# A change to a kernel

A Trainium2 kernel in Tile. Each change is traced through the code before it is run; then its result is given, and at the end why.

## The inputs

From the reference program:

~~~python
D_MODEL = 1024
BATCH = 1
SEQ = 1024
DEPTH = 1
GRID_W = 64
CTX_LEN = 256
EPS = 1e-6
RG_WIDTH = D_MODEL
RG_BLOCKS = 16
RG_BLOCK = RG_WIDTH // RG_BLOCKS
RG_C = 8.0
CONV_W = 4
CONV_PAD_LEFT = 2
ML_WIDTH = D_MODEL
ML_HEADS = 4
ML_HEAD_DIM = ML_WIDTH // ML_HEADS
ML_QKV_BLOCK = 4
ML_CHUNK = 64
N_IN = 2 * RG_WIDTH + 2 * ML_WIDTH + 2 * D_MODEL
D_FF = int(math.ceil(8 * D_MODEL / 3 / 256)) * 256
kernel_name = "hybrid_rglru_mlstm_dit_block"
~~~

The reference program's inputs, by name, type and shape:

~~~text
x: float32 [1, 1024, 1024]
c: float32 [1, 1024]
ctx: float32 [1, 256, 1024]
c_ctx: float32 [1024]
w_mod: float32 [1, 1024, 6144]
b_mod: float32 [1, 6144]
norm1_g: float32 [1, 1024]
norm2_g: float32 [1, 1024]
w_in: float32 [1, 1024, 6144]
rg_conv_w: float32 [1, 4, 1024]
rg_conv_b: float32 [1, 1024]
rg_wa: float32 [1, 2, 16, 64, 64]
rg_ba: float32 [1, 2, 1024]
rg_wx: float32 [1, 2, 16, 64, 64]
rg_bx: float32 [1, 2, 1024]
rg_lambda: float32 [1, 2, 1024]
ml_conv_w: float32 [1, 4, 1024]
ml_conv_b: float32 [1, 1024]
ml_wq: float32 [1, 256, 4, 4]
ml_wk: float32 [1, 256, 4, 4]
ml_wv: float32 [1, 256, 4, 4]
ml_wi: float32 [1, 2, 3072, 4]
ml_bi: float32 [1, 2, 4]
ml_wf: float32 [1, 2, 3072, 4]
ml_bf: float32 [1, 2, 4]
ml_norm_g: float32 [1, 1024]
ml_skip: float32 [1, 1024]
w_branch_rg: float32 [1, 1024, 1024]
w_branch_ml: float32 [1, 1024, 1024]
w_out: float32 [1, 1024, 1024]
w_ffn_in: float32 [1, 1024, 5632]
w_ffn_out: float32 [1, 2816, 1024]
final_norm_g: float32 [1024]
~~~

## The kernel

This version passes the check below. Parts that the changes do not touch are left out, as marked.

~~~python
from contextlib import ExitStack
import concourse.bass as bass
import concourse.tile as tile
from concourse import mybir
from concourse._compat import with_exitstack
F32 = mybir.dt.float32
F32R = mybir.dt.float32r
AF = mybir.ActivationFunctionType
ALU = mybir.AluOpType
PSUM = bass.MemoryType.PSUM
DRAM = bass.MemoryType.DRAM
D = 1024
T = 1024
TC = 256
KT = 8
EPS = 1e-6
NFF = 22
LP = 1284
XL = 1287
LAT = 259
NH = 4
NEG = -1e30
AHEAD = 3
EARLY = 8
KEEP = 4
ENG4 = {mybir.EngineType.PE, mybir.EngineType.Activation, mybir.EngineType.DVE, mybir.EngineType.Pool}
VEC = {}
# ... lines 28 to 32 left out
NVEC = _o
@with_exitstack
def hybrid_block(ctx, tc, xT, ctxT, vec, gbias, wmod, win, wbr, wbm, wo, wfi, wfo, qkvt, wif, rgw,
                 ident_d, masks_d, sel_d, gsel_d, outT, dbg=None):
    nc = tc.nc
    def pool(name, bufs=1, space=None):
        kw = {} if space is None else {"space": space}
        if space is not DRAM:
            kw["reuse_waits"] = "tile"
        return tc.tile_pool(name=name, bufs=bufs, **kw)
# ... lines 43 to 46 left out
    vt = cp.tile([128, NVEC], F32, name="vt")
    nc.sync.dma_start(vt, vec)
    def V(name, i=0, n=1):
        o = VEC[name][0] + i
        return vt[:, o:o + n]
    ident = cp.tile([128, 128], F32, name="ident")
    sel = cp.tile([128, 2], F32, name="sel")
    ones = cp.tile([128, 128], F32, name="ones")
    nc.gpsimd.memset(ones, 1.0)
    modc = cp.tile([128, 48, 2], F32, name="modc")
    a1 = cp.tile([128, KT, 2], F32, name="a1")
    a2 = cp.tile([128, KT], F32, name="a2")
    g1q = cp.tile([128, KT], F32, name="g1q")
    g2h = cp.tile([128, KT], F32, name="g2h")
    s2 = cp.tile([128, KT, 32], F32, name="s2")
    sp = cp.tile([128, 16], F32, name="sp")
    nsp = cp.tile([128, 16], F32, name="nsp")
    skh = cp.tile([128, KT], F32, name="skh")
    s_xm = dp.tile([KT, 128, LP], F32, name="s_xm")
    s_G = dp.tile([128, KT, 128], F32, name="s_G")
    s_v = dp.tile([KT, 128, 10, 128], F32, name="s_v")
    s_y = dp.tile([2, KT, 128, T], F32, name="s_y")
    s_g = dp.tile([2, KT, 128, T], F32, name="s_g")
    s_xs = dp.tile([KT, 128, T], F32, name="s_xs")
    s_h = dp.tile([NFF, 128, T], F32, name="s_h")
    s_e = dp.tile([EARLY, 2, 128, 512], F32, name="s_e")
    s_row = dp.tile([2, 2, 10, NH, 128], F32, name="s_row")
    def load_split(src, pl=None, tag="w", bufs=2, late=False):
        pl = wp if pl is None else pl
        r = wp.tile([128, KT, 128], F32, tag="wr", name="wr", bufs=3)
        nc.sync.dma_start(r, src)
        h = pl.tile([128, KT, 128], F32R, tag=tag + "h", name="wh", bufs=bufs)
        nc.gpsimd.tensor_scalar(h, r, 1.0, 0.0, op0=ALU.mult, op1=ALU.add)
        l = pl.tile([128, KT, 128], F32R, tag=tag + "l", name="wl", bufs=bufs)
        def low():
            nc.vector.tensor_tensor(l, r, h.bitcast(F32), op=ALU.subtract)
        if late:
            return h, l, low, r
        low()
        return h, l
    def gemm(w, movs, ks=range(KT), k0=0, k1=KT - 1):
        wh, wl = w[:2]
        for k in ks:
            f, e = k == k0, k == k1
            for o, h, l in movs:
                nc.tensor.matmul(o, lhsT=wh[:, k], rhs=h(k), start=f, stop=False)
            for o, h, l in movs:
                nc.tensor.matmul(o, lhsT=wh[:, k], rhs=l(k), start=False, stop=False)
            for o, h, l in movs:
                nc.tensor.matmul(o, lhsT=wl[:, k], rhs=h(k), start=False, stop=e)
    def at(h, k, sl):
        return h[k][:, sl] if isinstance(h, list) else h[:, k, sl]
    sls = [slice(0, 512), slice(512, 1024)]
    def halves(ps, h, l):
        return [(ps[:, t], (lambda k, t=t: at(h, k, sls[t])), (lambda k, t=t: at(l, k, sls[t]))) for t in range(2)]
    def act_pool():
        return (ap.tile([128, KT, T], F32R, tag="ah", name="ah"), ap.tile([128, KT, T], F32R, tag="al", name="al"))
    def rstd_cols(pool_, v, n, tag):
        P = v.shape[0]
        y = pool_.tile([P, n], F32, tag=tag + "y", name="ry")
        u = pool_.tile([P, n], F32, tag=tag + "u", name="ru")
        nc.scalar.activation(u, v, AF.Sqrt)
        nc.vector.reciprocal(y, u)
        nc.vector.tensor_tensor(u, y, y, op=ALU.mult)
        nc.vector.tensor_tensor(u, u, v, op=ALU.mult)
        nc.vector.tensor_scalar(u, u, -0.5, 1.5, op0=ALU.mult, op1=ALU.add)
        nc.vector.tensor_tensor(y, y, u, op=ALU.mult)
        return y
    def rms_cols(pool_, pc, acc, n):
        for c in range(n):
            nc.tensor.matmul(pc[:, c:c + 1], lhsT=acc[:, c * 128:(c + 1) * 128], rhs=ones[:, 0:1], start=True, stop=True)
        v = pool_.tile([128, n], F32, tag="rmsv", name="rmsv")
        nc.vector.tensor_scalar(v, pc[:, 0:n], 1.0 / D, EPS, op0=ALU.mult, op1=ALU.add)
        return rstd_cols(pool_, v, n, "rms")
    def bcast_col(pool_, y, out):
        dg = pool_.tile([128, 128], F32, tag="dg", name="dg", bufs=4)
        nc.vector.tensor_scalar(dg, ident, y, None, op0=ALU.mult)
        nc.tensor.matmul(out, lhsT=ones, rhs=dg, start=True, stop=True)
    def rms_bcast(pool_, pp, ctag, acc, n, outs):
        y = rms_cols(pool_, pp.tile([128, 512], F32, tag=ctag, name="prms"), acc, n)
        for c in range(n):
            bcast_col(pool_, y[:, c:c + 1], outs(c))
    def log1p_exp_neg(pool_, ab, tag):
        P, n = ab.shape
        d = pool_.tile([P, n], F32, tag=tag + "d", name="lpd")
        l = pool_.tile([P, n], F32, tag=tag + "l", name="lpl")
        z = pool_.tile([P, n], F32, tag=tag + "z", name="lpz")
        nc.scalar.activation(ab, ab, AF.Exp, scale=-1.0)
# ... lines 135 to 144 left out
    def modulate(pool_, x_k, m, a, sh, rb, h, l, tag, n):
        tmp = pool_.tile([128, n], F32, tag=tag, name="mtmp", bufs=2)
        nc.vector.scalar_tensor_tensor(tmp, x_k, a, rb, op0=ALU.mult, op1=ALU.mult)
        nc.scalar.activation(h, tmp, AF.Identity, bias=sh)
        nc.vector.scalar_tensor_tensor(l, tmp, sh, h.bitcast(F32), op0=ALU.add, op1=ALU.subtract)
    def conv(y, X, cw, cb, m):
        nc.vector.tensor_scalar(y, X[:, 0:LP], V(cw, m), V(cb, m), op0=ALU.mult, op1=ALU.add)
        for j in range(1, 4):
            nc.vector.scalar_tensor_tensor(y, X[:, j:j + LP], V(cw, 8 * j + m), y, op0=ALU.mult, op1=ALU.add)
    def conv_pads(X):
        nc.gpsimd.memset(X[:, 0:2], 0.0)
        nc.gpsimd.memset(X[:, 258:261], 0.0)
        nc.gpsimd.memset(X[:, 1285:1287], 0.0)
    uh, ul = act_pool()
    midp = tc.tile_pool(name="mid", bufs=1)
    mid = midp.__enter__()
    cols = mid.tile([128, 3, 128], F32, name="cols")
    decs = mid.tile([128, 128], F32, name="decs")
    ucp = tc.tile_pool(name="uc", bufs=1)
    uc = ucp.__enter__()
    ch = uc.tile([128, KT, TC], F32R, name="ch")
    cl = uc.tile([128, KT, TC], F32R, name="cl")
    wfp = tc.tile_pool(name="wf", bufs=1, side="right", reuse_waits="tile")
    wf_ = wfp.__enter__()
    with pool("p1g", bufs=2, space=PSUM) as pg_, pool("p1s", bufs=3, space=PSUM) as ps_, \
            pool("p1p", bufs=1, space=PSUM) as pc_:
        xpp = tc.tile_pool(name="xp", bufs=3, reuse_waits="tile")
        xp = xpp.__enter__()
        def new_x():
            X = xp.tile([128, XL], F32, tag="X", name="X")
            conv_pads(X)
            return X
        def put_latent(X, pg):
            Xv = X[:, 261:1285].rearrange("p (w r) -> p w r", r=16)
            for t in range(2):
                nc.scalar.activation(Xv[:, :, 8 * t:8 * t + 8], pg[:, t].rearrange("p (r w) -> p w r", r=8), AF.Copy)
        with pool("p0") as p0:
            nc.sync.dma_start(sel, sel_d)
            nc.sync.dma_start(ident, ident_d)
            t = p0.tile([128, 16], F32, name="sil")
            nc.scalar.activation(t, V("cc", 0, 16), AF.Tanh, scale=0.5)
            nc.vector.scalar_tensor_tensor(t, t, 1.0, V("cc", 0, 16), op0=ALU.add, op1=ALU.mult)
            nc.gpsimd.memset(s2, 0.0)
            nc.vector.tensor_scalar(s2[:, :, 0:2], t.rearrange("p (a b) -> p a b", b=2), 0.5, None, op0=ALU.mult)
            lam = V("lam", 0, 16)
            ab = p0.tile([128, 16], F32, name="lamab")
            nc.scalar.activation(ab, lam, AF.Abs)
            log1p_exp_neg(p0, ab, "lam")
            nc.vector.tensor_scalar(sp, lam, -1.0, 0.0, op0=ALU.mult, op1=ALU.max)
            nc.vector.tensor_tensor(sp, sp, ab, op=ALU.add)
            nc.vector.tensor_scalar(sp, sp, 8.0, None, op0=ALU.mult)
            nc.vector.tensor_scalar(nsp, sp, -1.0, None, op0=ALU.mult)
            nc.vector.tensor_scalar(skh, V("skip", 0, 8), 0.5, None, op0=ALU.mult)
            x_sb, c_sb = {}, {}
            def load_mod(*idx):
                for i in idx:
                    wms[i] = p0.tile([128, KT, 128], F32, tag="wm", name="wm", bufs=4)
                    nc.sync.dma_start(wms[i], wmod[i])
            def load_x(k):
                x_sb[k] = p0.tile([128, T], F32, tag="x", name="x", bufs=5)
                nc.sync.dma_start(x_sb[k], xT[:, k])
            def load_c():
                for j in range(2):
                    t_ = p0.tile([128, KT, 128], F32, tag="wm", name="wm", bufs=4).rearrange("p (a b) c -> p a (b c)", b=2)
                    nc.sync.dma_start(t_, ctxT[:, 4 * j:4 * j + 4])
                    for k in range(4):
                        c_sb[4 * j + k] = t_[:, k]
            accl = [p0.tile([128, T], F32, name=f"accl{i}") for i in range(2)]
            accc = p0.tile([128, TC], F32, name="accc")
            rb = p0.tile([128, T], F32, name="rb")
            shw = p0.tile([128, 2], F32, name="shw")
            wms = {}
            load_mod(8, 9)
            load_x(0)
            wfirst = [load_split(win[16], wf_, "f", late=True)]
            load_x(1)
            wfirst.append(load_split(win[17], wf_, "f", late=True))
            load_mod(10, 11)
            for k in (2, 3, 4):
                load_x(k)
            psms = {}
            def mod_a(*idx):
                psb = ps_.tile([128, 512], F32, tag="s", name="psmod")
                for i, ix in enumerate(idx):
                    r = wms[ix]
                    for k in range(KT):
                        q = k % 4
                        nc.tensor.matmul(psb[32 * q:32 * q + 32, 128 * i:128 * i + 128], lhsT=s2[:, k], rhs=r[:, k],
                                         start=k < 4, stop=k >= 4, tile_position=(0, 32 * q))
                mo = p0.tile([128, 512], F32, tag="mo", name="mo", bufs=2)
                nc.scalar.activation(mo[:, 0:128 * len(idx)], psb[:, 0:128 * len(idx)], AF.Copy)
                psms[idx] = mo
            def mod_b(*idx):
                mo, n, i0 = psms[idx], len(idx), idx[0]
                psm = ps_.tile([128, 512], F32, tag="s", name="psm")
                for i in range(n):
                    nc.tensor.matmul(psm[:, 2 * i:2 * i + 2], lhsT=mo[:, 128 * i:128 * i + 128], rhs=sel, start=True, stop=True)
                nc.vector.tensor_tensor(modc[:, i0:i0 + n], psm[:, 0:2 * n].rearrange("p (k c) -> p k c", c=2),
                                        V("b_mod", i0, n).unsqueeze(2).to_broadcast([128, n, 2]), op=ALU.add)
                if i0 >= 8:
                    k = i0 - 8
                    nc.vector.scalar_tensor_tensor(a1[:, k:k + n], modc[:, i0:i0 + n], 1.0,
                                                   V("n1g", k, n).unsqueeze(2).to_broadcast([128, n, 2]), op0=ALU.add, op1=ALU.mult)
            def ctx_sums():
                for k in range(KT):
                    if k == 0:
                        nc.scalar.activation(accc, c_sb[0], AF.Square)
                    else:
                        sq = p0.tile([128, TC], F32, tag="sqc", name="sqc", bufs=2)
                        nc.scalar.activation(sq, c_sb[k], AF.Square)
                        nc.gpsimd.tensor_tensor(accc, accc, sq, op=ALU.add)
            KB = (5, 6, 7, 0, 1, 2, 3, 4)
            def part(k, ms):
                for m in ms:
                    gemm(wfirst[m], halves(pgs[m], uh, ul), [k], *((0, 7) if m < 2 else (KB[0], KB[-1])))
            def unnormed(k):
                x_, h, l = x_sb[k], uh[:, k], ul[:, k]
                nc.scalar.activation(h, x_, AF.Copy, scale=a1[:, k, 0:1])
                sq = accl[k] if k < 2 else p0.tile([128, T], F32, tag="sq", name="sq", bufs=1)
                nc.scalar.activation(sq, x_, AF.Square)
                nc.vector.scalar_tensor_tensor(l, x_, a1[:, k, 0:1], h.bitcast(F32), op0=ALU.mult, op1=ALU.subtract)
                if k >= 2:
                    j = 0 if k in (2, 4, 6) else 1
                    (nc.vector if j else nc.gpsimd).tensor_tensor(accl[j], accl[j], sq, op=ALU.add)
            def normed(k):
                nc.vector.scalar_tensor_tensor(x_sb[k], x_sb[k], a1[:, k, 0:1], rb, op0=ALU.mult, op1=ALU.mult)
                nc.scalar.activation(uh[:, k], x_sb[k], AF.Identity, bias=modc[:, k, 0:1])
            def normed_low(k):
                h, l = uh[:, k].bitcast(F32), ul[:, k]
                nc.vector.scalar_tensor_tensor(l, x_sb[k], modc[:, k, 0:1], h, op0=ALU.add, op1=ALU.subtract)
            with tc.manual_schedule(engines=ENG4):
                pgs = [pg_.tile([128, 2, 512], F32, tag="g", name="pg") for _ in range(2)]
                mod_a(8, 9)
                mod_b(8, 9)
                unnormed(0)
                wfirst[0][2]()
                unnormed(1)
                wfirst[1][2]()
                load_mod(12, 13)
                mod_a(10, 11)
                part(0, (0, 1))
                mod_b(10, 11)
                load_x(5)
                load_x(6)
                unnormed(2)
                unnormed(3)
                part(1, (0, 1))
                load_mod(14, 15)
                mod_a(12, 13)
                load_x(7)
                part(2, (0, 1))
                mod_b(12, 13)
                unnormed(4)
                load_mod(4, 5)
                unnormed(5)
                part(3, (0, 1))
                mod_a(14, 15)
                load_mod(6, 7)
                part(4, (0, 1))
                mod_b(14, 15)
                unnormed(6)
                wfirst.append(load_split(win[18], late=True))
                load_mod(0, 1, 2, 3)
                unnormed(7)
                load_x(0)
                load_x(1)
                part(5, (0, 1))
                wfirst.append(load_split(win[19], late=True))
                mod_a(4, 5, 6, 7)
                part(6, (0, 1))
                mod_b(4, 5, 6, 7)
                load_c()
                nc.vector.tensor_tensor(accl[1], accl[1], accl[0], op=ALU.add)
                yr = rms_cols(p0, pc_.tile([128, 512], F32, tag="c", name="prms"), accl[1], 8)
                part(7, (0, 1))
                mod_a(0, 1, 2, 3)
                rbl = [ps_.tile([128, 512], F32, tag="s", name="rbl") for _ in range(2)]
                for j in range(2):
                    for c in range(4):
                        bcast_col(p0, yr[:, 4 * j + c:4 * j + c + 1], rbl[j][:, c * 128:c * 128 + 128])
                    nc.scalar.activation(rb[:, sls[j]], rbl[j], AF.Copy)
                mod_b(0, 1, 2, 3)
                psh = ps_.tile([128, 512], F32, tag="s", name="psh")
                for m in range(2):
                    for kk in range(KT):
                        nc.tensor.matmul(psh[:, m:m + 1], lhsT=wfirst[m][3][:, kk], rhs=modc[:, kk, 0:1], start=kk == 0, stop=kk == KT - 1)
                nc.vector.tensor_copy(shw, psh[:, 0:2])
                normed(5)
                wfirst[2][2]()
                normed(6)
                normed_low(5)
                load_x(2)
                normed_low(6)
                load_x(3)
                xs01 = [new_x() for _ in range(2)]
                for m in range(2):
                    put_latent(xs01[m], pgs[m])
                for m in range(2):
                    pgs.append(pg_.tile([128, 2, 512], F32, tag="g", name="pg"))
                wfirst[3][2]()
                normed(7)
                for i, k in enumerate(KB):
                    if i + 3 < KT:
                        normed(KB[i + 3])
                    if i + 2 < KT:
                        normed_low(KB[i + 2])
                    if i == 0:
                        load_x(4)
                    if i == 1:
                        ctx_sums()
                    part(k, (2, 3))
                    if i == 3:
                        yc = rms_cols(p0, pc_.tile([128, 512], F32, tag="c", name="prms"), accc, 2)
                    if i == 6:
                        rbc = ps_.tile([128, 512], F32, tag="s", name="rbc")
                        for c in range(2):
                            bcast_col(p0, yc[:, c:c + 1], rbc[:, c * 128:c * 128 + 128])
                    if i in (1, 3):
                        m = (i - 1) // 2
                        X = xs01[m]
                        xv = X[:, 261:1285].rearrange("p (w r) -> p w r", r=16)
                        nc.gpsimd.tensor_tensor(xv, xv, rb.rearrange("p (r w) -> p w r", r=16), op=ALU.mult)
                    if i in (5, 6):
                        m = i - 5
                        X = xs01[m]
                        nc.scalar.activation(X[:, 261:1285], X[:, 261:1285], AF.Identity, bias=shw[:, m:m + 1])
                for k in range(KT):
                    z, h, l = c_sb[k], ch[:, k], cl[:, k]
                    a, sh = a1[:, k, 1:2], modc[:, k, 1:2]
                    nc.vector.tensor_tensor(z, z, rbc[:, 0:TC], op=ALU.mult)
                    nc.scalar.activation(h, z, AF.Identity, scale=a, bias=sh)
                for k in range(KT):
                    z, h, l = c_sb[k], ch[:, k], cl[:, k]
                    a, sh = a1[:, k, 1:2], modc[:, k, 1:2]
                    nc.vector.tensor_scalar(z, z, a, sh, op0=ALU.mult, op1=ALU.add)
                    (nc.gpsimd if k % 3 == 2 else nc.vector).tensor_tensor(l, z, h.bitcast(F32), op=ALU.subtract)
            pgs = pgs[2:]
        with pool("p1") as p1:
            qvp = tc.tile_pool(name="qv", bufs=1, side="right", reuse_waits="tile")
            qv = qvp.__enter__()
            qk = qv.tile([128, 3, KT, 128], F32, name="qk")
            wi = qv.tile([128, 3, KT, 32], F32, name="wi")
            G = qv.tile([128, KT, 128], F32, name="G")
            wv = p1.tile([128, KT, 128], F32, name="wv")
            M = p1.tile([128, KT, 2, 32], F32, name="M")
            gacc = p1.tile([128, LP], F32, name="gacc")
            gs = p1.tile([128, 16], F32, name="gsel")
            gb = p1.tile([128, 2], F32, name="gb")
# ... lines 393 to 398 left out
            def small_mats():
                nc.vector.tensor_scalar(wi[:, 1], wi[:, 1], 1.0 / 16.0, None, op0=ALU.mult)
                for m in range(KT):
                    ps = ps_.tile([128, 512], F32, tag="s", name="psG")
                    nc.tensor.matmul(ps[:, 0:128], lhsT=qk[:, 0, m], rhs=qk[:, 1, m], start=True, stop=True)
                    nc.tensor.matmul(ps[:, 128:160], lhsT=qk[:, 0, m], rhs=wi[:, 0, m], start=True, stop=False)
                    nc.tensor.matmul(ps[:, 128:160], lhsT=qk[:, 1, m], rhs=wi[:, 1, m], start=False, stop=True)
                    nc.tensor.matmul(ps[:, 160:192], lhsT=qk[:, 2, m], rhs=wi[:, 2, m], start=True, stop=True)
                    nc.vector.tensor_copy(G[:, m], ps[:, 0:128])
                    nc.vector.tensor_scalar(M[:, m, 0], ps[:, 128:160], 0.5, None, op0=ALU.mult)
                    nc.vector.tensor_copy(M[:, m, 1], ps[:, 160:192])
            pcs = []
            def latent(m):
                wfirst.append(load_split(win[16 + m]))
                pgs.append(pg_.tile([128, 2, 512], F32, tag="g", name="pg"))
                gemm(wfirst[m], halves(pgs[-1], uh, ul))
            def context(m):
                pcs.append(pc_.tile([128, 512], F32, tag="c", name="pc"))
                gemm(wfirst[m], [(pcs[-1][:, 0:TC], lambda k: ch[:, k], lambda k: cl[:, k])])
            small_mats()
            nc.gpsimd.dma_start(s_G, G)
            qvp.__exit__(None, None, None)
            for m in range(KT):
                if m < 2:
                    X = xs01[m]
                else:
                    X = new_x()
# ... lines 426 to 434 left out
                y = p1.tile([128, LP], F32, tag="cy", name="cy", bufs=1)
                conv(y, X, "mlcw", "mlcb", m)
                xm = p1.tile([128, LP], F32, tag="xm", name="xm", bufs=3)
# ... lines 438 to 440 left out
                vs = p1.tile([128, 10, 128], F32, tag="vs", name="vs", bufs=2)
                for c0 in (0, 4, 8):
                    n = min(4, 10 - c0)
                    pv = ps_.tile([128, 512], F32, tag="s", name="pv")
# ... lines 445 to 452 left out
                else:
                    for a, b in ((0, 512), (512, 1024), (1024, LP)):
                        ps = ps_.tile([128, 512], F32, tag="s", name="pgt")
# ... lines 456 to 463 left out
            def tok(c):
                return c * 128 + (0 if c < 2 else LAT - 256)
            rwp = tc.tile_pool(name="rows", bufs=1, side="right", reuse_waits="tile")
            rw_ = rwp.__enter__()
            def rt(nm, n=128):
                return rw_.tile([128, n], F32, name=nm)
            pgr = ps_.tile([128, 512], F32, tag="s", name="pgr")
            for c in range(10):
                nc.tensor.matmul(pgr[:, 16 * c:16 * c + 16], lhsT=gacc[:, tok(c):tok(c) + 128], rhs=gs, start=True, stop=True)
            gcol = rw_.tile([128, 2, 2, 64], F32, name="gcol")
# ... lines 474 to 477 left out
            pr = ps_.tile([128, 512], F32, tag="s", name="prow")
# ... lines 479 to 494 left out
            pe = ps_.tile([128, 512], F32, tag="s", name="pend")
            er = rw_.tile([1, 4, 128], F32, name="er")
# ... lines 497 to 524 left out
            pk = ps_.tile([128, 512], F32, tag="s", name="pcol")
# ... lines 526 to 534 left out
    def side_gemm(mi):
        w = load_split(win[mi])
        pg = pg_.tile([128, 2, 512], F32, tag="g", name="pg")
        gemm(w, halves(pg, uh, ul))
        return pg
    def side_tanh(pg, t):
        nc.scalar.activation(t, pg.rearrange("p a b -> p (a b)"), AF.Tanh, scale=0.5)
        return t
    def side_store(j, m, pg, t):
        nc.gpsimd.dma_start(s_g[j, m], side_tanh(pg, t))
    sides = [(j, m) for j in range(2) for m in range(KT)]
    with pool("p2") as p2, pool("p2c", bufs=1, space=PSUM) as pc_:
        def rg_in(m):
            w = load_split(win[m])
            pg = pg_.tile([128, 2, 512], F32, tag="g", name="pg")
            pc = pc_.tile([128, 512], F32, tag="c", name="pc")
            gemm(w, halves(pg, uh, ul) + [(pc[:, 0:TC], lambda k: ch[:, k], lambda k: cl[:, k])])
            X = p2.tile([128, XL], F32, tag="X", name="X", bufs=3)
            conv_pads(X)
            nc.scalar.activation(X[:, 2:258], pc[:, 0:TC], AF.Copy)
            nc.scalar.activation(X[:, 261:1285], pg.rearrange("p a b -> p (a b)"), AF.Copy)
            xc = p2.tile([128, LP], F32, tag="xc", name="xc", bufs=2)
            conv(xc, X, "rgcw", "rgcb", m)
            return xc
        def rg_xsplit(xc):
            xh = p2.tile([128, LP], F32R, tag="xh", name="xh", bufs=2)
            xl = p2.tile([128, LP], F32R, tag="X", name="xl", bufs=3)
            nc.scalar.activation(xh, xc, AF.Identity)
            nc.vector.tensor_tensor(xl, xc, xh.bitcast(F32), op=ALU.subtract)
            return xh, xl
        def rg_weights(m):
            rw = wp.tile([128, KT, 128], F32, tag="wr", name="rw", bufs=3)[:, 0:4]
            nc.sync.dma_start(rw, rgw[:, m])
            rh = p2.tile([128, 4, 128], F32R, tag="rh", name="rh", bufs=1)
            rl = p2.tile([128, 4, 128], F32R, tag="rl", name="rl", bufs=1)
            nc.gpsimd.tensor_scalar(rh, rw, 1.0, 0.0, op0=ALU.mult, op1=ALU.add)
            nc.vector.tensor_tensor(rl, rw, rh.bitcast(F32), op=ALU.subtract)
            return rh, rl
        def rg_gates(m, xc, xh, xl, rh, rl):
            rr, ii = [], []
            for d in range(2):
                for j, (bn, dst) in enumerate((("ba", rr), ("bx", ii))):
                    pt = pc_.tile([128, 1536], F32, tag="gt", name="pt")
# ... lines 578 to 582 left out
                    g = p2.tile([128, LP], F32, tag=f"g{j}", name="g", bufs=2)
# ... lines 584 to 587 left out
        def rg_gelu_gemm(m):
            w = load_split(win[8 + m])
            pg = pg_.tile([128, 2, 512], F32, tag="g", name="pg")
            gemm(w, halves(pg, uh, ul))
            return pg
        def rg_gelu_in(m, pg):
            pgf = pg.rearrange("p a b -> p (a b)")
            gs = p2.tile([128, T], F32, tag="gs", name="gs", bufs=1)
            gx = p2.tile([128, T], F32, tag="gx", name="gx", bufs=1)
            nc.scalar.activation(gx, pgf, AF.Copy)
            nc.scalar.activation(gs, gx, AF.Square)
            nc.gpsimd.tensor_scalar(gs, gs, 0.044715, 1.0, op0=ALU.mult, op1=ALU.add)
            nc.gpsimd.tensor_tensor(gs, gs, gx, op=ALU.mult)
            return gs, gx
        def rg_out(m, rr, ii, gs, gx):
            av = []
            for d in range(2):
                a = p2.tile([128, LP], F32, tag="a", name="a", bufs=2)
                nc.scalar.activation(a, rr[d], AF.Exp, scale=nsp[:, 8 * d + m:8 * d + m + 1])
                nc.scalar.activation(rr[d], rr[d], AF.Tanh, scale=sp[:, 8 * d + m:8 * d + m + 1])
                a2_ = p2.tile([128, LP], F32, tag="a2", name="a2_", bufs=1)
# ... lines 609 to 628 left out
        with tc.manual_schedule(engines={mybir.EngineType.Activation}):
            xc = rg_in(0)
            xs_ = rg_xsplit(xc)
            for m in range(KT):
# ... lines 633 to 640 left out
                if last:
                    side_store(sj, sm, sg, p2.tile([128, LP], F32, tag="xc", name="st", bufs=2)[:, 0:T])
# ... lines 643 to 648 left out
    sidep = tc.tile_pool(name="side", bufs=1, side="right", reuse_waits="tile")
    sp_ = sidep.__enter__()
    def gate_out(n):
        for _ in range(n):
            j, m = sides.pop(0)
            side_store(j, m, side_gemm(32 + 8 * j + m), sp_.tile([128, T], F32, tag="t4", name="t4", bufs=3))
    with pool("p3") as p3, pool("p3s", bufs=4, space=PSUM) as ps_:
        masks = p3.tile([128, 2, 128], F32, name="masks")
        G = p3.tile([128, KT, 128], F32, name="G")
        nc.sync.dma_start(masks, masks_d)
        nc.sync.dma_start(G, s_G)
        def head(h, tm):
            xa = []
            for k in range(2):
                xk = p3.tile([128, LP], F32, tag="xa", name="xa", bufs=2)
                nc.sync.dma_start(xk, s_xm[2 * h + k])
                xa.append(xk)
            vv = p3.tile([128, 10, 257], F32, tag="vv", name="vv", bufs=1)
# ... lines 667 to 669 left out
            SW = p3.tile([128, 2, 8, 128], F32, tag="SW", name="SW", bufs=1)
            Sb = p3.tile([128, 2, 8, 128], F32, tag="Sb", name="Sb", bufs=1)
# ... lines 672 to 674 left out
            def col(j, c, d):
                o = 64 * d + 4 * c + h
                return cols[:, j, o:o + 1]
            q = p3.tile([128, 2, T], F32, tag="q", name="q", bufs=1)
            for k in range(2):
                pq = pg_.tile([128, 2, 512], F32, tag="g", name="pq")
# ... lines 681 to 684 left out
            for c0 in (0, 4):
                pS = ps_.tile([128, 4, 128], F32, tag="s", name="pS")
# ... lines 687 to 696 left out
            hb = p3.tile([128, 8, 256], F32, tag="hb", name="hb", bufs=1)
            mv = p3.tile([128, 8, 2], F32, tag="mv", name="mv", bufs=2)
            C = [None, None]
            kt = p3.tile([128, 10, 256], F32, tag="kt", name="kt", bufs=1)
            def keys(c):
                pT = ps_.tile([128, 512], F32, tag="s", name="pT")
                for k in range(2):
                    nc.tensor.transpose(pT[:, 128 * k:128 * k + 128], xa[k][:, tok(c):tok(c) + 128], ident)
                nc.scalar.activation(kt[:, c], pT[:, 0:256], AF.Copy)
            def wkeys(d, c):
                xw = p3.tile([128, 256], F32, tag="xw", name="xw", bufs=4)
                nc.gpsimd.tensor_scalar(xw, kt[:, c], col(1, c, d), None, op0=ALU.mult)
                return xw
            def wq(d, c):
                qs = p3.tile([128, 2, 128], F32, tag="qs", name="qs", bufs=4)
                nc.gpsimd.tensor_tensor(qs, q[:, :, (c - 2) * 128:(c - 1) * 128],
                                        Sb[:, d:d + 1, c - 2].to_broadcast([128, 2, 128]), op=ALU.mult)
                return qs
            def prep(d, c, last):
                return (wq(d, c) if c >= 2 else None), (None if last else wkeys(d, c))
            def step(d, c, pre):
                qs, xw = pre
                if c >= 2:
                    l = c - 2
                    po = ps_.tile([128, 512], F32, tag="s", name="po")
# ... lines 722 to 724 left out
                if xw is not None:
                    Cn = p3.tile([128, 2, 257], F32, tag=f"C{d}", name="Cn", bufs=2)
                    for k in range(2):
                        pC = ps_.tile([128, 512], F32, tag="s", name="pC")
# ... lines 729 to 736 left out
                if c >= 2:
                    r = p3.tile([128, 1], F32, tag="r", name="r", bufs=4)
                    den = p3.tile([128, 1], F32, tag="den", name="den", bufs=4)
# ... lines 740 to 745 left out
                    else:
                        nc.vector.scalar_tensor_tensor(hb[:, l], po[:, 0:256], r, hb[:, l], op0=ALU.mult, op1=ALU.add)
                        st = p3.tile([128, 6], F32, tag="st", name="st", bufs=2)
# ... lines 749 to 754 left out
            def ahead(i):
                if i < len(todo):
                    d, c, last = todo[i]
                    if not last and c not in done:
                        done.add(c)
                        keys(c)
                    pre[i] = prep(d, c, last)
# ... lines 762 to 766 left out
            v = p3.tile([128, 8], F32, tag="lnv", name="lnv")
# ... lines 768 to 771 left out
            for k in range(2):
                m = 2 * h + k
                y = p3.tile([128, T], F32, tag="y", name="y", bufs=1)
                for c0 in (0, 4):
                    pT = ps_.tile([128, 512], F32, tag="s", name="pT2")
# ... lines 777 to 787 left out
        for h in range(NH):
            tm = [side_tanh(side_gemm(24 + 2 * h + k), sp_.tile([128, T], F32, tag="t4", name="t4", bufs=3)) for k in range(2)]
# ... lines 790 to 794 left out
    if True:
        def mix_tiles():
            return ([mp_.tile([128, T], F32R, tag=f"yh{k}", name="yh") for k in range(KT)],
                    [mp_.tile([128, T], F32R, tag=f"yl{k}", name="yl") for k in range(KT)])
        def reload(h, l, src):
            nc.sync.dma_start(l.bitcast(F32), src)
            nc.scalar.activation(h, l.bitcast(F32), AF.Identity)
            nc.vector.tensor_tensor(l, l.bitcast(F32), h.bitcast(F32), op=ALU.subtract)
# ... lines 803 to 812 left out
        finp = tc.tile_pool(name="fin", bufs=1, side="right", reuse_waits="tile")
# ... lines 814 to 816 left out
        xs = fin.tile([128, KT, T], F32, name="xs")
# ... lines 818 to 820 left out
        def mod_late(n):
            ps = pg_.tile([128, 2, 512], F32, tag="g", name="pml")
            i0 = mods[0]
            for j in range(n):
                i = mods.pop(0)
                r = wp.tile([128, KT, 128], F32, tag="wr", name="wr", bufs=3)
                nc.sync.dma_start(r, wmod[i])
                nc.gpsimd.tensor_tensor(r, r, s2[:, :, 0:1].to_broadcast([128, KT, 128]), op=ALU.mult)
                mr = mp_.tile([128, 128], F32, tag="mr", name="mr", bufs=2)
                nc.vector.tensor_reduce(mr, r.rearrange("p k j -> p j k"), axis=mybir.AxisListType.X, op=ALU.add)
                nc.tensor.matmul(ps[:, 0, j:j + 1], lhsT=mr, rhs=ones[:, 0:1], start=True, stop=True)
            nc.vector.tensor_tensor(modc[:, i0:i0 + n, 0], ps[:, 0, 0:n], V("b_mod", i0, n), op=ALU.add)
        mh, ml = None, None
        nw = load_split(wbr[0])
        for pass_ in range(2 * KT):
# ... lines 836 to 838 left out
            pg = pg_.tile([128, 2, 512], F32, tag="g", name="pg")
# ... lines 840 to 846 left out
            else:
# ... lines 848 to 850 left out
                tg = mp_.tile([128, T], F32, tag="tg", name="tg", bufs=1)
# ... lines 852 to 866 left out
        def area(t, o):
            return lambda k: t[:, 2 * o + k // 2, sls[k % 2]]
# ... lines 869 to 871 left out
        def out_proj(m, t, acc):
            sl = sls[t]
            w = load_split(wo[m])
            po = pg_.tile([128, 2, 512], F32, tag="g", name="po")
# ... lines 876 to 880 left out
            else:
                sq = fin.tile([128, 512], F32, tag="sq", name="sq", bufs=1)
                nc.scalar.activation(sq, xs[:, m, sl], AF.Square)
                nc.vector.tensor_tensor(acc, acc, sq, op=ALU.add)
        def scaled(m, t, rb):
            z = xs[:, m, sls[t]]
            nc.vector.scalar_tensor_tensor(z, z, a2[:, m:m + 1], rb, op0=ALU.mult, op1=ALU.mult)
            return z
        def shifted(z, m, h, l):
            sh = modc[:, 24 + m, 0:1]
            nc.scalar.activation(h, z, AF.Identity, bias=sh)
            nc.vector.scalar_tensor_tensor(l, z, sh, h.bitcast(F32), op0=ALU.add, op1=ALU.subtract)
        accs = [fin.tile([128, 512], F32, tag="acc", name="acc", bufs=2) for _ in range(2)]
        for m in range(KT):
            out_proj(m, 0, accs[0])
        for m in range(KT + 2):
            if m < KT:
                out_proj(m, 1, accs[1])
            if m == 0:
                y = rms_cols(fin, pg_.tile([128, 2, 512], F32, tag="g", name="prms")[:, 0], accs[0], 4)
            elif m == 1:
                pr = pg_.tile([128, 2, 512], F32, tag="g", name="pr")[:, 0]
# ... lines 903 to 909 left out
        dsh = fin.tile([128, 4], F32, name="dsh")
# ... lines 911 to 915 left out
    for n in ("T2", "T3", "T4"):
        hl_ = [ts.tile([128, 4, 512], F32R, tag=n + x, name="t" + x) for x in "hl"]
        opB[n] = tuple((lambda k, t_=t_: t_[:, k]) for t_ in hl_)
    pq = ctx.enter_context(pool("ffg", bufs=8, space=PSUM))
    def bank(tag="p", bufs=8):
        return pq.tile([128, 512], F32, tag=tag, name="p" + tag, bufs=bufs)
    def prod(w, B):
        (wh, wl), (bh, bl) = w, B
        o = bank()
        n = 4
        for k in range(n):
            nc.tensor.matmul(o, lhsT=wh(k), rhs=bh(k), start=k == 0, stop=False)
            nc.tensor.matmul(o, lhsT=wh(k), rhs=bl(k), start=False, stop=False)
            nc.tensor.matmul(o, lhsT=wl(k), rhs=bh(k), start=False, stop=k == n - 1)
        return o
    def half(w, j):
        return tuple((lambda k, x=x: x[:, 4 * j + k]) for x in w)
    def tile_c():
        return cr.tile([128, 512], F32, tag="c", name="c", bufs=12)
    def add(o, v, p):
        nc.vector.tensor_tensor(o, v, p, op=ALU.add)
        return o
    class Quad:
        def __init__(self, src0, src1):
            self.src = src0, src1
            self.r0 = self.raw(src0)
            self.early = False
            h = wp.tile([128, KT, 128], F32R, tag="wh", name="wh", bufs=2)
            nc.gpsimd.tensor_scalar(h, self.r0, 1.0, 0.0, op0=ALU.mult, op1=ALU.add)
            l = wp.tile([128, KT, 128], F32R, tag="wl", name="wl", bufs=2)
            nc.vector.tensor_tensor(l, self.r0, h.bitcast(F32), op=ALU.subtract)
            self.w0 = h, l
        def raw(self, src):
            r = wp.tile([128, KT, 128], F32, tag="wr", name="wr", bufs=3)
            nc.sync.dma_start(r, src)
            return r
        def combos(self):
# ... lines 953 to 955 left out
            def parts(v):
                h = ff.tile([128, 4, 128], F32R, tag="oh", name="oh", bufs=6)
                l = ff.tile([128, 4, 128], F32R, tag="ol", name="ol", bufs=6)
                nc.gpsimd.tensor_scalar(h, v, 1.0, 0.0, op0=ALU.mult, op1=ALU.add)
                nc.vector.tensor_tensor(l, v, h.bitcast(F32), op=ALU.subtract)
                return tuple((lambda k, x=x: x[:, k]) for x in (h, l))
            def comb(a, b, op):
                v = ff.tile([128, 4, 128], F32, tag="os", name="os", bufs=3)
                nc.vector.tensor_tensor(v, a, b, op=op)
                return v
# ... lines 966 to 972 left out
        def first(self, kept=None):
            ps = [prod(half(self.w0, i), opB[n]) for i, n in ((0, "B11"), (1, "B21"))]
            self.uv = [tile_c() for _ in range(2)]
            for i in range(2):
                nc.scalar.activation(self.uv[i], ps[i], AF.Copy)
                if kept is not None:
                    nc.sync.dma_start(kept[i], self.uv[i])
            self.kept = kept
# ... lines 981 to 995 left out
    NP = NFF // 2
    crp = pool("cs")
    cr = crp.__enter__()
    def quad(n):
        j, kind = n // 2, n % 2
        return Quad(wfi[j + kind * NFF], wfi[j + NP + kind * NFF])
# ... lines 1002 to 1029 left out
    def gated(j, kind, q, gs):
        if kind == 0:
            for p in q:
                t = ff.tile([128, 512], F32, tag="th", name="th", bufs=2)
                nc.scalar.activation(t, p, AF.Tanh, scale=0.5)
                nc.vector.scalar_tensor_tensor(p, t, 1.0, p, op0=ALU.add, op1=ALU.mult)
            return q
        for i, p in enumerate(q):
            nc.vector.tensor_tensor(p, gs[i], p, op=ALU.mult)
            f, t = ((j, 0), (j + NP, 1), (j + NP, 0), (j, 1))[i]
            nc.gpsimd.dma_start(s_h[f, :, sls[t]], p)
# ... lines 1041 to 1043 left out
    def hidden(f, pl, tag, bufs):
        i = order.index(f) % KT
        if i // 4 not in hhl:
            hhl[i // 4] = ap.tile([128, KT, T], F32R, tag=("ah", "al")[i // 4], name="hh")
        hh, hl = (hhl[i // 4][:, i % 4 + o] for o in (0, 4))
        g = pl.tile([128, KT, 128], F32, tag=tag, name="g", bufs=bufs).rearrange("p a b -> p (a b)")
        nc.sync.dma_start(g, s_h[f])
        nc.scalar.activation(hh, g, AF.Identity)
        nc.vector.tensor_tensor(hl, g, hh.bitcast(F32), op=ALU.subtract)
        return hh, hl
# ... lines 1054 to 1066 left out
    fin = ctx.enter_context(tc.tile_pool(name="res", bufs=1, side="right", reuse_waits="tile"))
    xs = fin.tile([128, KT, T], F32, name="xs")
    with pool("ffo") as fp:
        warm = fp.tile([128, 1], F32, name="warm")
# ... lines 1071 to 1073 left out
        def out_part(po, m, sl, ws, hs):
            n = len(hs)
            for i in range(n):
                (wh, wl), (hh, hl) = ws[i], hs[i]
                nc.tensor.matmul(po, lhsT=wh[:, m], rhs=hh[:, sl], start=i == 0, stop=False)
                nc.tensor.matmul(po, lhsT=wh[:, m], rhs=hl[:, sl], start=False, stop=False)
                nc.tensor.matmul(po, lhsT=wl[:, m], rhs=hh[:, sl], start=False, stop=i == n - 1)
        def group(fs):
            return [hidden(f, fp, "fg", 3) for f in fs], [load_split(wfo[f], fp, "o", 6) for f in fs]
# ... lines 1083 to 1093 left out
        def last_out(sl, hooks, last=False):
            n = sl.stop - sl.start
            acc = fp.tile([128, 512], F32, tag="acc", name="acc", bufs=3)
            for m in range(KT):
# ... lines 1098 to 1103 left out
                else:
                    sq = fp.tile([128, 512], F32, tag="sq", name="sq", bufs=2)[:, 0:n]
# ... lines 1106 to 1112 left out
        class Norm:
            def __init__(self, sl, acc, last=False):
                self.sl, self.acc, self.last, self.n = sl, acc, last, sl.stop - sl.start
            def cols(self):
                self.y = rms_cols(fp, bank(), self.acc, self.n // 128)
            def out(self):
# ... lines 1119 to 1122 left out
                if not self.last:
                    rs = fp.tile([128, 512], F32, tag="rs", name="rs", bufs=2)
# ... lines 1125 to 1139 left out
    def __init__(self, t):
        self.t = t
    def tile(self, *a, **k):
        return self.t
_INS = ["xT", "ctxT", "vec", "gbias", "wmod", "win", "wbr", "wbm", "wo", "wfi", "wfo", "qkvt", "wif", "rgw",
        "ident", "masks", "sel", "gsel"]
def layout(inputs):
    import numpy as np
    f = {k: np.asarray(v) for k, v in inputs.items()}
    def chan(v):
        v = v.reshape(-1, 128)
        return v.T
    def tiles(w):
        K, N = w.shape
        return np.ascontiguousarray(w.reshape(K // 128, 128, N // 128, 128).transpose(2, 1, 0, 3))
    def toks(x):
        return np.ascontiguousarray(x[0].T.reshape(KT, 128, -1).transpose(1, 0, 2))
# ... lines 1157 to 1202 left out
        "win": tiles(f["w_in"][0]), "wbr": tiles(f["w_branch_rg"][0]), "wbm": tiles(f["w_branch_ml"][0]),
# ... lines 1204 to 1208 left out
def kernel(**inputs):
# ... lines 1210 to 1217 left out
    for name in _INS:
        a = _np.ascontiguousarray(lay[name])
        arrays[f"in_{name}"] = a
        args.append(nc.dram_tensor(f"in_{name}", a.shape, _mybir.dt.from_np(a.dtype), kind="ExternalInput").ap())
    args.append(nc.dram_tensor("out_0", (128, KT, T), F32, kind="ExternalOutput").ap())
# ... lines 1223 to 1228 left out
~~~

## The check

Each version is built for the chip and then run in the instruction-level simulator with its race detector on. The run must end, and the outputs must be finite and agree with the reference within bounds. A version can fail by a data race, a semaphore race, a deadlock, NaN or inf, wrong values, a read of memory that it has not written, or a refusal by the build. The simulator fills memory that was never written with NaN and refuses most reads of bytes that still belong to an earlier tile. Tile gives a tile its slot at its first write; tiles of one tag take their slots in the order in which the code first writes them, while other ready work may be reordered; a deadlock over slots is found when the kernel is built.

## Change 1, to the kernel above

~~~diff
--- before.py
+++ after.py
@@ -217,11 +217,10 @@
             load_mod(8, 9)
             load_x(0)
             wfirst = [load_split(win[16], wf_, "f", late=True)]
+            load_mod(10, 11)
             load_x(1)
             wfirst.append(load_split(win[17], wf_, "f", late=True))
-            load_mod(10, 11)
-            for k in (2, 3, 4):
-                load_x(k)
+            load_x(2)
             psms = {}
             def mod_a(*idx):
                 psb = ps_.tile([128, 512], F32, tag="s", name="psmod")
@@ -257,12 +256,13 @@
             def part(k, ms):
                 for m in ms:
                     gemm(wfirst[m], halves(pgs[m], uh, ul), [k], *((0, 7) if m < 2 else (KB[0], KB[-1])))
-            def unnormed(k):
-                x_, h, l = x_sb[k], uh[:, k], ul[:, k]
-                nc.scalar.activation(h, x_, AF.Copy, scale=a1[:, k, 0:1])
+            def un_h(k):
+                nc.scalar.activation(uh[:, k], x_sb[k], AF.Copy, scale=a1[:, k, 0:1])
+            def un_lo(k):
+                nc.vector.scalar_tensor_tensor(ul[:, k], x_sb[k], a1[:, k, 0:1], uh[:, k].bitcast(F32), op0=ALU.mult, op1=ALU.subtract)
+            def un_sq(k):
                 sq = accl[k] if k < 2 else p0.tile([128, T], F32, tag="sq", name="sq", bufs=1)
-                nc.scalar.activation(sq, x_, AF.Square)
-                nc.vector.scalar_tensor_tensor(l, x_, a1[:, k, 0:1], h.bitcast(F32), op0=ALU.mult, op1=ALU.subtract)
+                nc.scalar.activation(sq, x_sb[k], AF.Square)
                 if k >= 2:
                     j = 0 if k in (2, 4, 6) else 1
                     (nc.vector if j else nc.gpsimd).tensor_tensor(accl[j], accl[j], sq, op=ALU.add)
@@ -276,59 +276,69 @@
                 pgs = [pg_.tile([128, 2, 512], F32, tag="g", name="pg") for _ in range(2)]
                 mod_a(8, 9)
                 mod_b(8, 9)
-                unnormed(0)
+                load_mod(12, 13)
+                load_x(3)
+                load_x(4)
+                un_h(0)
                 wfirst[0][2]()
-                unnormed(1)
+                un_lo(0)
+                mod_a(10, 11)
+                load_mod(14, 15)
+                un_h(1)
+                un_lo(1)
                 wfirst[1][2]()
-                load_mod(12, 13)
-                mod_a(10, 11)
+                un_sq(0)
+                load_x(5)
+                mod_b(10, 11)
                 part(0, (0, 1))
-                mod_b(10, 11)
-                load_x(5)
+                un_h(2)
+                un_lo(2)
+                un_sq(1)
                 load_x(6)
-                unnormed(2)
-                unnormed(3)
                 part(1, (0, 1))
-                load_mod(14, 15)
                 mod_a(12, 13)
+                un_h(3)
+                un_lo(3)
+                un_sq(2)
                 load_x(7)
                 part(2, (0, 1))
                 mod_b(12, 13)
-                unnormed(4)
-                load_mod(4, 5)
-                unnormed(5)
+                load_mod(4, 5, 6, 7)
+                un_h(4)
+                un_lo(4)
                 part(3, (0, 1))
                 mod_a(14, 15)
-                load_mod(6, 7)
+                wfirst.append(load_split(win[18], late=True))
+                un_sq(3)
+                mod_b(14, 15)
+                load_x(0)
+                un_h(5)
+                un_lo(5)
+                un_sq(4)
+                load_x(1)
                 part(4, (0, 1))
-                mod_b(14, 15)
-                unnormed(6)
-                wfirst.append(load_split(win[18], late=True))
+                un_h(6)
+                un_lo(6)
+                un_sq(5)
+                part(5, (0, 1))
+                un_h(7)
+                un_lo(7)
+                un_sq(6)
+                un_sq(7)
+                part(6, (0, 1))
+                mod_a(4, 5, 6, 7)
                 load_mod(0, 1, 2, 3)
-                unnormed(7)
-                load_x(0)
-                load_x(1)
-                part(5, (0, 1))
+                nc.vector.tensor_tensor(accl[1], accl[1], accl[0], op=ALU.add)
                 wfirst.append(load_split(win[19], late=True))
-                mod_a(4, 5, 6, 7)
-                part(6, (0, 1))
+                part(7, (0, 1))
                 mod_b(4, 5, 6, 7)
+                yr = rms_cols(p0, pc_.tile([128, 512], F32, tag="c", name="prms"), accl[1], 8)
                 load_c()
-                nc.vector.tensor_tensor(accl[1], accl[1], accl[0], op=ALU.add)
-                yr = rms_cols(p0, pc_.tile([128, 512], F32, tag="c", name="prms"), accl[1], 8)
-                part(7, (0, 1))
-                mod_a(0, 1, 2, 3)
                 rbl = [ps_.tile([128, 512], F32, tag="s", name="rbl") for _ in range(2)]
                 for j in range(2):
                     for c in range(4):
                         bcast_col(p0, yr[:, 4 * j + c:4 * j + c + 1], rbl[j][:, c * 128:c * 128 + 128])
                     nc.scalar.activation(rb[:, sls[j]], rbl[j], AF.Copy)
-                mod_b(0, 1, 2, 3)
-                psh = ps_.tile([128, 512], F32, tag="s", name="psh")
-                for m in range(2):
-                    for kk in range(KT):
-                        nc.tensor.matmul(psh[:, m:m + 1], lhsT=wfirst[m][3][:, kk], rhs=modc[:, kk, 0:1], start=kk == 0, stop=kk == KT - 1)
-                nc.vector.tensor_copy(shw, psh[:, 0:2])
                 normed(5)
                 wfirst[2][2]()
                 normed(6)
@@ -353,6 +363,16 @@
                     if i == 1:
                         ctx_sums()
                     part(k, (2, 3))
+                    if i == 0:
+                        mod_a(0, 1, 2, 3)
+                    if i == 1:
+                        mod_b(0, 1, 2, 3)
+                    if i == 2:
+                        psh = ps_.tile([128, 512], F32, tag="s", name="psh")
+                        for m in range(2):
+                            for kk in range(KT):
+                                nc.tensor.matmul(psh[:, m:m + 1], lhsT=wfirst[m][3][:, kk], rhs=modc[:, kk, 0:1], start=kk == 0, stop=kk == KT - 1)
+                        nc.vector.tensor_copy(shw, psh[:, 0:2])
                     if i == 3:
                         yc = rms_cols(p0, pc_.tile([128, 512], F32, tag="c", name="prms"), accc, 2)
                     if i == 6:
~~~

### Trace

1. The diff, in order.
 - Prologue: `load_mod(10, 11)` moves between the two `late=True` splits; only `load_x(2)` remains after them. Tags `wm` (4 slots), `x` (5), `wr` (3).
 - `unnormed` becomes `un_h` (ACT), `un_lo` (DVE) and `un_sq` (ACT, then DVE or Pool). Buffers `uh`, `ul`, `accl`, tag `sq` (1 slot).
 - The first half of the manual schedule is reordered: loads, `mod_a`/`mod_b`, `part(k, (0, 1))`, splits of `win[18]` and `win[19]`. PSUM tags `s` (3 slots), `g`, `c`.
 - `mod_a(0, 1, 2, 3)`, `mod_b(0, 1, 2, 3)` and the `psh`/`shw` block leave their place before `normed(5)`.
 - They return inside `for i, k in enumerate(KB)`: `mod_a` after the part at i=0, `mod_b` after the part at i=1, `psh` after the part at i=2.

2. Scales for the split helpers. `mod_b(8, 9)` writes `a1[:, 0:2]` before `un_h(0)` and `un_h(1)`. `mod_b(10, 11)` writes `a1[:, 2:4]` before `un_h(2)` and `un_h(3)`. `mod_b(12, 13)` precedes `un_h(4)`, and `un_h(5)` comes later still. `mod_b(14, 15)` precedes `un_h(6)` and `un_h(7)`. Every `un_lo(k)` follows its `un_h(k)`, and each `part(k, (0, 1))` follows both. All scales exist in time.

3. Sums of squares. `un_sq(0)` and `un_sq(1)` write `accl[0]` and `accl[1]` directly. k=2, 4, 6 add into `accl[0]` on Pool, and k=3, 5, 7 into `accl[1]` on DVE. `un_sq(7)` precedes the final addition of `accl[0]`, which precedes `rms_cols`. The sum is complete.

4. Tag `x`, five slots. First tiles are 0, 1, 2, 3, 4. The load of 5 follows `un_sq(0)`, 6 follows `un_sq(1)`, 7 follows `un_sq(2)`, the second 0 follows `un_sq(3)`, and the second 1 follows `un_sq(4)`. Each has a released slot at that point in code order. `x_sb[0]` is rebound only after its last unnormed reader. Later, `load_x(2)` follows `normed_low(5)`, `load_x(3)` follows `normed_low(6)`, and `load_x(4)` at i=0 follows `normed_low(7)`.

5. Tag `wm`, four slots, first written as 8, 9, 10, 11, 12, 13, 14, 15, 4, 5, 6, 7, 0, 1, 2, 3, then two context tiles. The context tiles need slots released by `mod_a(0, 1, 2, 3)`, now after the part at i=0. Their first reader is `ctx_sums()` at i=1, later on ACT. PE reaches `mod_a` without any context value, because i=0 reads `uh[:, 5]` and `ul[:, 5]`. This move makes no cycle by itself.

6. Tag `wr`, three slots: r16, r17, r18, r19. r16 and r17 are `wfirst[m][3]`, read by the moved `psh` at i=2. Question: does r19 wait for that read? If r19 were tied to r16's slot, Pool's `h` for `win[19]` would wait for `psh`, while PE's part at i=0 reads `wfirst[3][0]` and stands before `psh`; that would be a cycle. However, slots come from a free pool, and r18 has only two readers: Pool's `h`, and `wfirst[2][2]()` on DVE after `normed(5)`.

7. Following the r18 route: `wfirst[2][2]()` stands behind `normed(5)`, which needs `rb`. `rb` comes from ACT copies of `rbl`, which need `yr`, the sums and PE broadcasts. No Pool instruction placed after the `win[19]` split feeds these. So r18 can be released while Pool waits, r19 can take its slot, and Pool's `h` then runs before the part at i=0. The cycle depends on the slot choice and is not certain.

8. Shifts for the normed passes. `normed(k)` issues `nc.scalar.activation(uh[:, k], x_sb[k], AF.Identity, bias=modc[:, k, 0:1])`, so it reads `modc[:, k]`. For k=5, 6, 7 the writer is `mod_b(4, 5, 6, 7)`, which writes `modc[:, 4:8]` before `normed(5)`. For k=0 to 3 the only writer is `mod_b(0, 1, 2, 3)`, through `modc[:, i0:i0 + n]` with i0=0 and n=4.
 - i=0: `KB[3]` is 0, so `normed(0)` reads `modc[:, 0, 0:1]`; `mod_b` has not been issued. `normed_low(7)` follows, then the part on k=5, then `mod_a(0, 1, 2, 3)`.
 - i=1: `KB[4]` is 1, so `normed(1)` reads `modc[:, 1, 0:1]`; `normed_low(KB[3])` is `normed_low(0)`, reading `modc[:, 0, 0:1]` again. The part on k=6 follows, and only then `mod_b(0, 1, 2, 3)`.
 - i=2: `normed(2)` and `normed_low(1)` come after the write.
 - i=4: `normed(4)` reads column 4, since `KB[7]` is 4, written long before.

9. Can scheduling put the write first? Dependencies follow the order in which the code issues accesses: the read comes first, so the later write is ordered after it as write-after-read. ACT and DVE are also in `ENG4`, kept in code order, and `normed_low(0)` stands ahead of `mod_b`'s addition on DVE. Earlier calls wrote only columns 8 to 15 and 4 to 7, and no printed line fills `modc`. Columns 0 and 1 are therefore unwritten when read. The Trainium skill's ScalarE page gives `func(scale * in + bias)`, so the NaN fill would enter every element of `uh[:, 0]` and `uh[:, 1]`, and through them the parts for m=2 and 3.

10. The moved `psh` block. It reads `modc[:, 0:8, 0:1]` at i=2, after `mod_b` at i=1. `shw` is written there and first used at i=5. The multiplications of `xs01` by `rb` at i=1 and 3 do not need `shw`. Its columns are accumulated one after the other, each opened by `start=kk == 0`, so the second clear does not harm the finished first sum. This block is sound.

11. Weighing. The read of `modc[:, 0, 0:1]` before its only write is certain on every schedule that builds. A slot cycle over `wr` would come earlier, at the build, but needs r19 to be bound to r16's or r17's slot rather than r18's. The forecast is a failure by a read of never-written memory at `normed(0)`, with NaN as its visible form.

Verdict before the run: it reads memory that it has not written, or goes out of bounds (chance of passing: 3 in 100).

### Result

The version read memory that it had not written, or went out of bounds.

~~~text
RuntimeError: Attempt to read data for sbuf tensor modc_72 (id: 10) accessed memory that's uninitialized
~~~

## Trying a fix

Step 8 found it: tensor `modc_72` (id 10) is tile `modc`, with columns 0 and 1 read by `normed(0)`, `normed(1)` and `normed_low(0)` before `mod_b(0, 1, 2, 3)`. Both modulation calls must precede the `KB` loop; `psh` is sound at i=2.

~~~diff
--- before.py
+++ after.py
@@ -354,4 +354,6 @@
                 wfirst[3][2]()
                 normed(7)
+                mod_a(0, 1, 2, 3)
+                mod_b(0, 1, 2, 3)
                 for i, k in enumerate(KB):
                     if i + 3 < KT:
@@ -364,8 +366,4 @@
                         ctx_sums()
                     part(k, (2, 3))
-                    if i == 0:
-                        mod_a(0, 1, 2, 3)
-                    if i == 1:
-                        mod_b(0, 1, 2, 3)
                     if i == 2:
                         psh = ps_.tile([128, 512], F32, tag="s", name="psh")
~~~

`mod_b` now writes columns 0 to 3 ahead of every reader in the loop, including `psh`. `mod_a` needs only `wm` tiles 0 to 3, whose slots tiles 4 to 7 release, and PSUM slots freed by the `rbl` copies. The `wr` order is unchanged: `psh` still holds r16 and r17 past the first loop part, so r19 must take r18's slot, which `wfirst[2][2]()` releases beforehand. Chance of passing: 85 in 100.

The patched version passed the check.

The run confirms that the write is now ahead of every reader; the patched version was not run on a chip. The patch cures the fault, but gives up the place that the change gave the two modulation calls among the first loop parts. "must precede the `KB` loop" is too strong: the top of i=0, ahead of `normed(0)`, would do, with the same issue order. "needs only" is false: `mod_a` also reads `s2` and needs one of two `mo` slots. Its PSUM slot need not come from the `rbl` copies: its one tile of tag `s` can take the slot that the addition of `mod_b(4, 5, 6, 7)` releases.

## Why change 1 failed

The deciding rule is that dependencies follow the order in which the code issues accesses, so a later write cannot serve an earlier read. Before the change, `mod_b(0, 1, 2, 3)` stood ahead of `normed(5)`, and so ahead of all lookahead reads in the loop.

On a chip, the bias would be whatever SBUF held, giving wrong `uh[:, 0]` and `uh[:, 1]`. The failing version was not run there.

The trace in hindsight. The forecast was right, and step 8 decided it; step 9 correctly rules out a schedule that puts the write first.

Step 11 is false in "with NaN as its visible form": the visible form was a RuntimeError refusing the uninitialized read. Step 9's spread of the NaN fill into `uh` and the parts was not seen, since the run stopped at that read.

The doubt of steps 6 and 7 over `wr` was settled once the failing version was built and reached the simulator, since a deadlock over slots is found when the kernel is built; the patched version keeps `psh` at i=2, behind the part that reads `wfirst[3][0]`, and it passed too, so that suspected cycle was none. Left-out lines could bear only on the assumption of steps 8 and 9 that nothing else fills `modc[:, 0:4]` earlier, and the message agrees with that assumption.

To carry over. When a producer moves into a loop that prefetches ahead, compute for each trip which index the lookahead call reads, and check that the producer of that column is issued before it.
